# A change to a kernel

A Trainium2 kernel in raw Bass. Each change is traced through the code before it is run; then its result is given, and at the end why.

## The inputs

From the reference program:

~~~python
D_MODEL = 1024
BATCH = 1
SEQ = 256
DEPTH = 1
CHUNK = 64
GM_GROUPS = 8
GM_GROUP_DIM = D_MODEL // GM_GROUPS
GM_WIDTH = GM_GROUPS * GM_GROUP_DIM
GM_BLOCK = 128
DN_HEADS = 8
DN_DK = 128
DN_DV = 128
DN_KEY = DN_HEADS * DN_DK
DN_VAL = DN_HEADS * DN_DV
DN_CONV = 4
MOE_GROUPS = 4
MOE_EXPERTS_PER_GROUP = 8
N_EXPERTS = MOE_GROUPS * MOE_EXPERTS_PER_GROUP
MOE_TOPK = 2
D_EXPERT = D_MODEL // 2
MOE_BLOCK = 128
LN_EPS = 1e-5
RMS_EPS = 1e-6
L2_EPS = 1e-6
DEEPNORM_ALPHA = (2 * DEPTH) ** 0.25
DEEPNORM_BETA = (8 * DEPTH) ** -0.25
IN_SIZES = (2 * GM_WIDTH, 2 * DN_KEY + DN_VAL, DN_VAL, DN_HEADS, DN_HEADS, D_MODEL, D_MODEL)
IN_WIDTH = 2 * GM_WIDTH + 2 * DN_KEY + 2 * DN_VAL + 2 * DN_HEADS + 2 * D_MODEL
DEPTH_2 = 2
EPS = 1e-6
BLOCK = 128
MLA_HEADS = 8
MLA_Q_LORA = 256
MLA_KV_LORA = 128
MLA_NOPE = 64
MLA_ROPE = 32
MLA_V = 64
ROPE_BASE = 10000.0
DIL_HEADS = 8
DIL_HEAD_DIM = 64
DIL_PATTERNS = ((128, 1), (512, 4), (2048, 16))
SWA_Q_HEADS = 16
def setup_inputs(seed=0):
    out = dict(first_inputs(seed))
    for name, value in second_inputs(seed + 1).items():
        if name != "x":
            out[name + "_2"] = value
    return out
def setup_inputs(seed=0):
    import zlib
    import numpy as np
    out = dict(_drawn_inputs(seed))
    spreads = {}
    factors = {'b_in': 8.0,
     'gm_ln_g': 8.0,
     'gm_ln_b': 8.0,
     'gm_b_s': 6.979,
     'dn_norm_w': 8.0,
     'b_rg': 8.0,
     'b_re': 8.0,
     'e_q_norm_2': 7.219,
     'e_kv_norm_2': 4.369,
     'ffn_norm_2': 2.984,
     'o_sinks_2': 3.844}
    for name, (base, spread) in spreads.items():
        noise = np.random.default_rng([zlib.crc32(name.encode()), seed]).standard_normal(out[name].shape)
        drawn = base * np.exp(spread * noise) if base else spread * noise
        out[name] = __import__('jax').numpy.asarray(drawn.astype(out[name].dtype))
    for name, factor in factors.items():
        out[name] = (out[name] * factor).astype(out[name].dtype)
    return out
~~~

## The kernel

This version passes the check below. Parts that the changes do not touch are left out, as marked.

~~~python
from contextlib import ExitStack
import numpy as np
import concourse.bass as bass
from concourse import mybir
F32 = mybir.dt.float32
F16 = mybir.dt.float16
I32 = mybir.dt.int32
U32 = mybir.dt.uint32
F32R = mybir.dt.float32r
ALU = mybir.AluOpType
ACT = mybir.ActivationFunctionType
AX = mybir.AxisListType
P = 128
T = 256
NB = T // P
D = 1024
KD = D // P
HEADS = 8
CHUNK = 64
UNITS = HEADS * NB
EXPERTS = 32
GROUPS = 4
# ... lines 23 to 28 stand in the diff
D_FF = 2816
FF_BLOCKS = D_FF // P
MLA_Q, MLA_KV, NOPE, ROPE, VDIM = 256, 128, 64, 32, 64
SWA_HEADS = 16
ALPHA = 2.0 ** 0.25
# ... lines 34 to 39 left out
SLOT = 4096
PAGES = 13
PAGE = KD * T
BANK = 512
# ... lines 44 to 50 stand in the diff
ROWS = {"a_log": 0, "dt_bias": 8, "b_a": 16, "b_b": 24, "b_router": 32, "sinks": 68}
NROWS = 84
HALF = D // 2
# ... lines 54 to 60 stand in the diff
    i = np.arange(P)[:, None]
    j = np.arange(P)[None, :]
    same = i // CHUNK == j // CHUNK
    f32 = [np.eye(P), np.ones((P, P)), same & (i <= j), i < j]
    masks = [same & (i > j), same & (i <= j)]
# ... lines 66 to 72 stand in the diff
    swa = np.where((dist >= 0) & (dist < 128), -dist, NEG)
    causal = np.where(dist >= 0, 0, NEG)
    ang = np.arange(T)[None, :] * (10000.0 ** (-np.arange(0, ROPE, 2) / ROPE))[:, None]
# ... lines 76 to 87 left out
    for part in ("gm_v", "gm_u", "gate_a"):
        items += [(part, 0), (part, 1)]
    items += [("w_pa", 0), ("w_pa", 1)]
    for part in ("dn_q", "dn_k", "dn_v", "dn_z", "gate_b"):
        items += [(part, 0), (part, 1)]
    items += [("w_pb", 0), ("w_pb", 1), ("w_o", 0), ("w_o", 1)]
    before = len(items)
# ... lines 95 to 101 left out
def build(nc, io, out, phases=3):
    items, moe_first = stream_items()
    item_no = {it: n for n, it in enumerate(items)}
    with ExitStack() as ctx:
# ... lines 106 to 115 left out
        def S(name):
            name = shared(name)[0]
            if name not in sems:
                sems[name] = ctx.enter_context(nc.semaphore(name))
            return sems[name]
        def V(name, n):
            return S(name), shared(name)[1] + n
# ... lines 123 to 134 left out
        psum = ctx.enter_context(nc.psum_tensor("psum", [P, 8, BANK], F32))
# ... lines 136 to 141 left out
        def page(n, count=1):
            return pages[:, n * PAGE:(n + count) * PAGE]
# ... lines 144 to 151 left out
        def col(name, k=0):
            c = COLS[name] + k
            return cols[:, c:c + 1]
# ... lines 155 to 161 left out
        def slot(n, floats=SLOT):
            s = slot_no(n)
            return ring[:, s * SLOT:s * SLOT + floats]
        ident, ones = table("identity"), table("ones")
        full = [S(f"bank{b}_full") for b in range(8)]
        free = [S(f"bank{b}_free") for b in range(8)]
        landed = [S(f"slot{s}_landed") for s in range(SLOTS)]
        uses = [0] * 8
        place = {}
        released = {}
        def bank_of(name, use=0):
            return psum[:, place[name][0], :]
        def await_full(eng, name):
            b, n = place[name]
            eng.wait_ge(full[b], n)
            return psum[:, b, :]
        def evacuated(name):
            return free[place[name][0]], place[name][1]
        def empty(ins, name):
            ins.then_inc(free[place[name][0]], 1)
# ... lines 182 to 185 left out
        def part(name, start, size):
            return nc.alloc_sbuf_tensor_at(name, [P, size], F32R, offset=pages_at + 4 * start)[:]
# ... lines 188 to 201 left out
        mix_high = ring_part("mix_hi", MIXER_SLOTS * SLOT, SLOT)
        mix_highs = [mix_high[:, c * CHUNK_SIZE:(c + 1) * CHUNK_SIZE] for c in range(2)]
        h_part = {p_: ring_part(f"h_{p_}", (MIXER_SLOTS + 1) * SLOT + n * PAGE, PAGE).rearrange("p (k t) -> p k t", t=T)
# ... lines 205 to 210 stand in the diff
        wab_part = {p_: part(f"wab_{p_}", PAGE + n * P, P).rearrange("p (k c) -> p k c", k=KD)
                    for n, p_ in enumerate(("hi", "lo"))}
        def chunk_of(ap, c, width=256, size=CHUNK_SIZE):
# ... lines 214 to 234 left out
            def do(self, ins, name=None):
                if name is None:
                    self.n += 1
                    ins.then_inc(self.sem, 1)
                    self.last = (self.sem, self.n)
                elif name in place:
                    empty(ins, name)
                    self.last = (free[place[name][0]], place[name][1])
                else:
                    own = shared(name)[0]
                    self.counts[own] = self.counts.get(own, 0) + 1
                    ins.then_inc(S(name), 1)
                    self.last = (S(name), self.counts[own])
            def settle(self):
                self.eng.wait_ge(*self.last)
# ... lines 250 to 252 left out
        def _(pe):
            turn = [0]
            def take(name, bank=None):
                if bank is None:
                    bank = PROJ_BANKS[turn[0] % len(PROJ_BANKS)]
                    turn[0] += 1
                if uses[bank]:
                    pe.wait_ge(free[bank], uses[bank])
                uses[bank] += 1
                place[name] = (bank, uses[bank])
                return psum[:, bank, :]
            def give(ins, name):
                ins.then_inc(full[place[name][0]], 1)
# ... lines 266 to 271 left out
            def mm(o, lhsT, rhs, start, stop):
                return pe.matmul(o, lhsT, rhs, start=start, stop=stop, skip_group_check=True)
# ... lines 274 to 325 left out
            def transposes(name, srcs, bank=None):
                o = take(name, bank)
                for j, s in enumerate(srcs):
                    last = pe.transpose(o[:, j * P:(j + 1) * P], s, ident)
                give(last, name)
# ... lines 331 to 427 left out
            X, XT, Y, LT = units(5), units(4), units(9), units(12)
# ... lines 429 to 536 left out
            mm(o[0:EXPERTS, 96:97], pick[:, 0, :], ones[:, 0:1], True, False)
            give(mm(o[0:EXPERTS, 96:97], pick[:, 1, :], ones[:, 0:1], False, True), "rank")
# ... lines 539 to 545 stand in the diff
                name = f"xs{k}"
                o = take(name)
                for b in range(NB):
                    for p_ in ("hi", "lo"):
# ... lines 550 to 562 stand in the diff
                    for g in range(2):
                        last = mm(psum[g * CAP:(g + 1) * CAP, r, half * T:(half + 1) * T], xe[:, r, k, :],
# ... lines 565 to 570 left out
            def expert_y(r, w2):
                w = w2.rearrange("p (f c) -> p f c", c=D)
# ... lines 573 to 584 stand in the diff
            place["moe_base"] = tuple(base)
            with pe.Fori(0, EXPERTS // 2) as it:
                land = lambda n: pe.wait_ge(landed[slot_no(n)], it * 16 + 16 * nth_landing(n))
                for r in range(2):
                    n = moe_first + 3 * r
                    pe.wait_ge(free[r], it + base[r])
                    pe.wait_ge(*V("xe_ready", it * 2 + r + 1))
                    land(n)
                    expert_h(r, slot(n), 0).then_inc(S("w1_read"), 1)
# ... lines 594 to 653 stand in the diff
                o = take(name)
                q, k = pairs
# ... lines 656 to 683 left out
            def ffn(nm, layer):
                first = item_no[(nm, 0)]
                base = list(uses)
                for b in range(3):
                    if base[b]:
                        pe.wait_ge(free[b], base[b])
                place[nm] = tuple(base)
                def gate_up(j, steps):
# ... lines 692 to 702 left out
                    last.then_inc(full[j % 3], 1)
                def down(j, steps):
# ... lines 705 to 707 left out
                    for b in range(4):
                        if j == 0 and uses[4 + b]:
                            pe.wait_ge(free[4 + b], uses[4 + b])
                    for b in range(4):
# ... lines 712 to 715 left out
                        if end:
                            last.then_inc(full[4 + b], 1)
# ... lines 718 to 828 left out
        def _(act_e):
# ... lines 830 to 838 left out
            def act(o, i, func, name=None, **kw):
                if func in (ACT.Ln, ACT.Exp):
                    use_tables("ln_exp")
                elif func in (ACT.Silu, ACT.Gelu, ACT.Sigmoid):
                    use_tables(func)
                st.do(act_e.activation(o, i, func, **kw), name)
# ... lines 845 to 884 left out
            def spread_high(nm, dst, gain=None):
                for i in range(4):
# ... lines 887 to 889 left out
                    else:
                        for k in (2 * i, 2 * i + 1):
                            act(dst[:, k, :], v[:, k % 2 * T:(k % 2 + 1) * T], ACT.Identity, "spread_high" if k % 2 else None,
                                scale=col(gain, k))
# ... lines 894 to 998 left out
            for q4 in range(4):
                act_e.sem_inc(free[place[f"wc{q4}"][0]], 1)
# ... lines 1001 to 1035 left out
            act_e.wait_ge(*V("group_centered", 1))
            act(page(11)[:, 80:96].rearrange("p (b g) -> p b g", b=NB)[:, :, 0:GROUPS],
                page(11)[:, 80:96].rearrange("p (b g) -> p b g", b=NB)[:, :, 0:GROUPS], ACT.Exp, "group_exp")
# ... lines 1039 to 1060 stand in the diff
                    act_e.wait_ge(full[r], it + base[r] + 1)
# ... lines 1062 to 1098 stand in the diff
            if phases < 3:
                return
            def token_rstd(no, ready):
# ... lines 1102 to 1113 left out
            def attend(sec, nheads, sink=False, first_pair=None):
                for i in range(nheads // 2 + 1):
# ... lines 1116 to 1130 left out
                    if i >= 1:
# ... lines 1132 to 1138 left out
                        for h2 in range(2):
                            act_e.sem_inc(free[place[f"{sec}t{n}_{h2}"][0]], 1)
            def gate_up_high(nm, layer, j, steps):
# ... lines 1142 to 1145 left out
                act_e.activation(gu_part["hi"][j % 2], slot(n)[:, 0:gu_size], ACT.Copy).then_inc(S("gu_high"), 1)
            def ffn(nm, layer, next_pairs=None):
                silu_buf = page(2)[:, 1280:2048].rearrange("p (r t) -> p r t", t=T)
                def one(j, steps):
# ... lines 1150 to 1154 left out
                    act_e.activation(down_part["hi"][j % 2], src, ACT.Copy).then_inc(S("down_high"), 1)
# ... lines 1156 to 1158 left out
                    act_e.activation(silu_buf[:, j % 3, :], psum[:, j % 3, 0:T], ACT.Silu).then_inc(S(f"{nm}_silu"), 1)
# ... lines 1160 to 1191 left out
            for k in range(2):
                act(page(9)[:, 1024 + k * T:1024 + (k + 1) * T], v[:, k * T:(k + 1) * T], ACT.Identity, "cqT" if k else None,
                    scale=col("q_norm", k))
# ... lines 1195 to 1253 left out
        def _(ve):
            st = Steps(ve, "dve_step")
            do, settle = st.do, st.settle
            def bc(ap, axis, shape):
                return ap.unsqueeze(axis).broadcast_to(shape)
# ... lines 1259 to 1270 left out
            def layer_stats(n):
# ... lines 1272 to 1277 left out
                ve.sem_inc(S("layer_stats"), 1)
# ... lines 1279 to 1324 left out
            do(ve.tensor_tensor(wab_part["lo"], ab[:, 0:P].rearrange("p (k c) -> p k c", k=KD), wab_part["hi"], ALU.subtract),
               "wab_split")
# ... lines 1327 to 1330 left out
            for n in range(4):
                b_, n_ = place[f"gm_v{n}"]
# ... lines 1333 to 1348 left out
            for n in range(4):
                v = await_full(ve, f"spatial{n}")
                b_, n_ = place[f"gm_u{n}"]
# ... lines 1352 to 1358 left out
            for part, off in (("gate_a", 0), ("gate_a_", 2)):
                for n in range(2):
                    b_, n_ = place[f"{part}{n}"]
# ... lines 1362 to 1422 left out
            for q4 in range(4):
# ... lines 1424 to 1433 left out
                b_, n_ = place[f"L_t{q4}"]
# ... lines 1435 to 1476 left out
            for c in range(T // CHUNK):
# ... lines 1478 to 1490 left out
                if c < T // CHUNK - 1:
                    if c > 0:
                        b_, n_ = place[f"o{c}"]
# ... lines 1494 to 1509 left out
            b_, n_ = place["o3"]
# ... lines 1511 to 1532 left out
            def residual(alpha, names, stats, first_pair=None):
                for n, name in enumerate(names):
                    if first_pair is not None and n < 2:
                        split_low(first_pair + n + 1)
                    v = await_full(ve, name)
                    h = piece(tm(0), n)
                    if alpha is None:
                        do(ve.tensor_tensor(h, h, v, ALU.add), name)
                    else:
                        do(ve.scalar_tensor_tensor(h, h, alpha, v, ALU.mult, ALU.add), name)
                    settle()
                    stats(n)
# ... lines 1545 to 1549 left out
            r11 = page(11)
# ... lines 1551 to 1568 left out
            iota = page(10)[:, KD * 36:KD * 36 + ASSIGN]
# ... lines 1570 to 1601 left out
            eh = lambda s: r11[:, 320 + 64 * s:384 + 64 * s].rearrange("p (b e) -> p b e", b=NB)
# ... lines 1603 to 1608 left out
            v = await_full(ve, "rank")
# ... lines 1610 to 1612 left out
            do(ve.tensor_copy(starts[0:1, EXPERTS:EXPERTS + 1], r11[0:1, 252:253]))
            do(ve.tensor_copy(r11[:, 576:640], v[:, 0:64]), "rank")
            v = await_full(ve, "start")
# ... lines 1616 to 1631 stand in the diff
                do(ve.tensor_scalar(onehot[:, b, :], iota, pos(0, b), None, ALU.is_equal))
            settle()
# ... lines 1634 to 1704 stand in the diff
                return
            attn = lambda n: page(10)[:, n * SPAN:(n + 1) * SPAN]
# ... lines 1707 to 1765 left out
            def gate_up_low(nm, j, steps):
                steps.step(ve, "gu_high", j)
                ve.tensor_tensor(gu_part["lo"][j % 2], slot(item_no[(nm, 0)] + j)[:, 0:gu_size],
                                 gu_part["hi"][j % 2], ALU.subtract).then_inc(S("gu_split"), 1)
            def ffn(nm, layer, next_pairs=None):
                base = place[nm]
                silu_buf = page(2)[:, 1280:2048].rearrange("p (r t) -> p r t", t=T)
                def one(j, steps):
# ... lines 1774 to 1776 left out
                    ve.tensor_tensor(down_part["lo"][j % 2], slot(item_no[(nm, 0)] + j)[:, gu_size:gu_size + down_size],
                                     down_part["hi"][j % 2], ALU.subtract).then_inc(S("down_split"), 1)
                    j3 = j % 3
                    ve.wait_ge(S(f"{nm}_silu"), steps.at(j + 1, 6))
                    ve.tensor_tensor(hidden[:, j3, :], silu_buf[:, j3, :], psum[:, j3, T:2 * T], ALU.mult).then_inc(free[j3], 1)
# ... lines 1782 to 1784 left out
                    ve.tensor_copy(hidden_part["hi"][:, j3, :], hidden[:, j3, :]).then_inc(S("hidden_high"), 1)
                    steps.step(ve, "hidden_high", j)
                    ve.tensor_tensor(hidden_part["lo"][:, j3, :], hidden[:, j3, :], hidden_part["hi"][:, j3, :],
                                     ALU.subtract).then_inc(S("hidden_split"), 1)
# ... lines 1789 to 1874 left out
        def _(pool):
# ... lines 1876 to 1896 left out
            for q4 in range(4):
                b_, n_ = place[f"qk{q4}"]
                pool.wait_ge(full[b_], n_)
            per_token(v3(3), v3(7), ab[:, 96:112], "kbg_ready")
            st.settle()
            per_token(v3(7), v3(7), ab[:, 112:128], "kdec_ready")
            if phases >= 2:
# ... lines 1904 to 1913 stand in the diff
                with pool.Fori(0, EXPERTS // 2) as it:
                    for r in range(2):
                        start = pool.value_load(starts[0:1, bass.ds(it * 2 + r, 1)], min_val=0, max_val=ASSIGN)
                        pool.wait_ge(full[r], it + base[r])
                        pool.tensor_copy(xe[:, r, :, :], xs[:, :, bass.ds(start, CAP)]).then_inc(S("xe_ready"), 1)
                most = pool.value_load(starts[0:1, EXPERTS:EXPERTS + 1], min_val=0, max_val=T)
                pool.wait_ge(full[0], base[0] + EXPERTS // 2)
                with pool.If(most > CAP):
# ... lines 1922 to 1929 stand in the diff
        def _(sp):
            for b in range(NB):
# ... lines 1932 to 1944 left out
            def await_slot(n):
                if n < moe_first:
                    if n >= MIXER_SLOTS:
                        sp.wait_ge(*released[n - MIXER_SLOTS])
                elif n >= moe_first + SLOTS:
                    sp.wait_ge(*released[n - SLOTS])
                elif slot_no(n) < MIXER_SLOTS:
                    sp.wait_ge(*released[max(m for m in range(moe_first) if slot_no(m) == slot_no(n))])
                else:
                    b, nth = place["w_o3" if slot_no(n) == MIXER_SLOTS else "gate_b_1"]
                    sp.wait_ge(full[b], nth)
            def load(n, name, i):
# ... lines 1957 to 1959 left out
                sp.dma_start(slot(n, floats), src).then_inc(landed[slot_no(n)], 16)
# ... lines 1961 to 1967 left out
            b_, n_ = place["o3"]
            sp.wait_ge(full[b_], n_)
            sp.dma_start(page(10)[:, 0:N_ROUTER], io["router"]).then_inc(S("router_landed"), 16)
            sp.dma_start(page(12), io["ln1"][0:1, :].partition_broadcast(P)).then_inc(S("router_landed"), 16)
            if phases >= 2:
                for r in range(2):
                    for x, name in enumerate(("w1", "w3", "w2")):
                        n = moe_first + 3 * r + x
                        await_slot(n)
                        sp.dma_start(slot(n), io[name][r]).then_inc(landed[slot_no(n)], 16)
                b_, n_ = place["xs7"]
                sp.wait_ge(full[b_], n_)
                sp.dma_start(page(1), io["ln2"][0:1, :].partition_broadcast(P)).then_inc(S("ln2_landed"), 16)
                base = place["moe_base"]
                with sp.Fori(1, EXPERTS // 2) as it:
                    for r in range(2):
                        n = moe_first + 3 * r
                        sp.wait_ge(*V("w1_read", it * 2 + r - 1))
                        src = expert_src("w1", it * 2 + r)
                        sp.dma_start(slot(n), src).then_inc(landed[slot_no(n)], 16)
# ... lines 1988 to 1994 stand in the diff
                most = sp.value_load(starts[0:1, EXPERTS:EXPERTS + 1], min_val=0, max_val=T)
                with sp.If(most > CAP):
# ... lines 1997 to 2007 stand in the diff
                    if items[n] == ("ffn1", 4):
                        sp.wait_ge(*V("swa_o_ready", SWA_HEADS // 2))
                        sp.dma_start(page(10)[:, 0:D], io["final"][0:1, :].partition_broadcast(P)).then_inc(S("final_landed"), 16)
            if phases == 3:
                for n in range(4):
                    sp.wait_ge(*V("final_tokens", n + 1))
                    b, half = n % NB, n // NB
                    sp.dma_start(out[b * P:(b + 1) * P, half * HALF:(half + 1) * HALF], piece(tm(11), n)).then_inc(S("stored"), 16)
# ... lines 2016 to 2026 left out
def ab_stage(ve, st, S, ab, row, await_full, bc):
# ... lines 2028 to 2046 left out
def lay_out(inputs, tables, iota):
# ... lines 2048 to 2052 left out
    cols = np.concatenate([
        blocks(f["gm_ln_g"]), blocks(f["gm_ln_b"]),
        blocks(f["attn_norm_2"][0]), blocks(f["attn_norm_2"][1]), blocks(f["ffn_norm_2"][0]),
# ... lines 2056 to 2062 stand in the diff
    swap = lambda w: np.concatenate([w[..., ROPE // 2:], w[..., :ROPE // 2]], axis=-1)
    kr = e_in[:, 384:416]
    e_in = np.concatenate([e_in[:, 0:416], swap(kr), e_in[:, 416:]], axis=1)
# ... lines 2066 to 2081 left out
    def experts(w):
# ... lines 2083 to 2113 left out
~~~

## The check

Each version is built for the chip and then run in the instruction-level simulator with its race detector on. The run must end, and the outputs must be finite and agree with the reference within bounds. A version can fail by a data race, a semaphore race, a deadlock, NaN or inf, wrong values, a read of memory that it has not written, or a refusal by the build. The simulator fills memory that was never written with NaN and refuses most reads of bytes that still belong to an earlier tile.

## Change 1, to the kernel above

~~~diff
--- before.py
+++ after.py
@@ -23,6 +23,7 @@
 FE = 512
 CAP = 64
 MAX_PASSES = T // CAP
+BUILT = MAX_PASSES - 1
 ASSIGN = 2 * T
 SORTED = ASSIGN + MAX_PASSES * CAP
 LORA = 448
@@ -44,7 +45,7 @@
 COLS = {}
 _at = 0
 for _name, _n in (("gm_g", 8), ("gm_b", 8), ("att0", 8), ("att1", 8), ("ffn0", 8), ("ffn1", 8), ("b_in", 64), ("conv", 96), ("dn_norm", 1), ("q_norm", 2),
-                  ("kv_norm", 1), ("eps5", 1), ("eps6", 1), ("qscale", 1)):
+                  ("kv_norm", 1), ("eps5", 1), ("eps6", 1), ("qscale", 1), ("zero", 1), ("tokno", 2)):
     COLS[_name] = _at
     _at += _n
 NCOLS = _at
@@ -54,7 +55,7 @@
 CHUNK_SIZE = SLOT // 2
 TABLES = ("identity", "ones", "cumulate", "before")
 MASKS = ("strict_low", "incl_up", "first", "first_t", "level2", "level4", "level8", "level16", "level32")
-N_ROUTER = KD * 36 + ASSIGN + 64
+N_ROUTER = KD * 36 + ASSIGN + 64 + P
 SPAN = P + T
 NCONST = len(TABLES) * P + NCOLS + NROWS
 def shape_tables():
@@ -66,7 +67,7 @@
     level = lambda s: (i // (2 * s) == j // (2 * s)) & (i // s % 2 == 1) & (j // s % 2 == 0)
     masks += [level(1), level(1).T] + [level(s) for s in (2, 4, 8, 16, 32)]
     experts = np.arange(EXPERTS)
-    iota = np.concatenate([np.arange(ASSIGN), experts, experts // (EXPERTS // GROUPS)])
+    iota = np.concatenate([np.arange(ASSIGN), experts, experts // (EXPERTS // GROUPS), np.arange(P) % CAP])
     dist = np.concatenate([i - j, i - j + P, i - j], axis=1)
     mult = sum(((dist >= 0) & (dist <= w) & (dist % r == 0)).astype(int) for w, r in ((128, 1), (512, 4), (2048, 16)))
     dil = np.where(mult > 0, -dist, NEG)
@@ -205,6 +206,13 @@
                   for n, p_ in enumerate(("hi", "lo"))}
         htm = {p_: part(f"htm_{p_}", n * PAGE, PAGE).rearrange("p (b c) -> p b c", b=NB) for p_, n in (("hi", 1), ("lo", 5))}
         onehot = part("onehot", 8 * PAGE, NB * ASSIGN).rearrange("p (b s) -> p b s", b=NB)
+        y_part = {p_: part(f"y_{p_}", 8 * PAGE + n * 2 * HALF, 2 * HALF).rearrange("p (r c) -> p r c", r=2)
+                  for n, p_ in enumerate(("hi", "lo"))}
+        spots = part("spots", 9 * PAGE + 2 * T, 2 * T).rearrange("p (r t) -> p r t", r=2)
+        actT = page(9)[:, 0:2 * T].rearrange("p (r s) -> p r s", r=2)
+        slot_table = page(11)[:, 1536:1536 + MAX_PASSES * 64].rearrange("p (c n) -> p c n", c=MAX_PASSES)
+        slot_rows = page(11)[:, 1024:1536].rearrange("p (s b n) -> p s b n", s=2, b=NB)
+        slot_vals = page(11)[:, 768:1024].rearrange("p (s b n) -> p s b n", s=2, b=NB)
         split_pairs = []
         page_high = {n: part(f"w_hi{n}", n * PAGE, PAGE) for n in (1, 2, 3, 4, 5)}
         page_part = {n: part(f"in{n}", n * PAGE, PAGE).rearrange("p (k t) -> p k t", t=T) for n in (1, 2, 3, 4, 6, 8, 9)}
@@ -539,7 +547,9 @@
             pe.wait_ge(*V("counts_spread", 1))
             o = take("start", 5)
             give(mm(o[:, 0:EXPERTS], page(11)[0:EXPERTS, 640:640 + P], table("before")[0:EXPERTS, 0:EXPERTS], True, True), "start")
-            gated = page(8)[:, NB * ASSIGN:2 * NB * ASSIGN].rearrange("p (b s) -> p b s", b=NB)
+            for n in range(4):
+                o = take(f"acc{n}", 4 + n)
+                mm(o, ident, col("zero").broadcast_to([P, HALF]), True, False)
             pe.wait_ge(*V("onehot_ready", NB))
             pe.wait_ge(*V("htm_low", 4))
             for k in range(KD):
@@ -550,13 +560,15 @@
                         last = mm(o, htm[p_][:, b, k * P:(k + 1) * P], onehot[:, b, :], b == 0 and p_ == "hi",
                                   b == NB - 1 and p_ == "lo")
                 give(last, name)
-            pe.wait_ge(*V("gated_ready", NB))
-            for b in range(NB):
-                transposes(f"gt{b}", [gated[:, b, s * P:(s + 1) * P] for s in range(4)])
+            def slot_products(o):
+                for s in range(2):
+                    for b in range(NB):
+                        last = mm(o[:, 0:64], slot_rows[:, s, b, :], slot_vals[:, s, b, :], s + b == 0, s + b == 2)
+                return last
+            pe.wait_ge(*V("slot_parts", 1))
+            give(slot_products(take("slots")), "slots")
             xe = page(9)[:, 1024:2048].rearrange("p (r k s) -> p r k s", r=2, k=KD)
             act = page(10)[:, 1536:2048].rearrange("p (r s) -> p r s", r=2)
-            actT = page(8)[:, 1024:1536].rearrange("p (r s) -> p r s", r=2)
-            yrow = page(8)[:, 0:1024].rearrange("p (r s) -> p r s", r=2)
             def expert_h(r, w, half):
                 w = w.rearrange("p (k c) -> p k c", k=KD)
                 for k in range(KD):
@@ -573,12 +585,15 @@
                 for f in range(FE // P):
                     for g in range(2):
                         a = (f % 2) * P + (f // 2) * CAP
-                        last = mm(psum[g * CAP:(g + 1) * CAP, 4 + r, :], actT[:, r, a:a + CAP],
+                        last = mm(psum[g * CAP:(g + 1) * CAP, 2 + r, :], actT[:, r, a:a + CAP],
                                   w[:, f, g * 512:(g + 1) * 512], f == 0, f == FE // P - 1)
                 return last
-            def expert_z(r):
-                for c in range(4):
-                    last = pe.transpose(psum[:, 6 + r, c * P:(c + 1) * P], yrow[:, r, c * P:(c + 1) * P], ident)
+            def scatter(r):
+                for p_ in ("hi", "lo"):
+                    for b in range(NB):
+                        for g in range(2):
+                            last = mm(psum[:, 4 + NB * g + b, :], spots[g * CAP:(g + 1) * CAP, r, b * P:(b + 1) * P],
+                                      y_part[p_][g * CAP:(g + 1) * CAP, r, :], False, False)
                 return last
             pe.wait_ge(*V("starts_ready", 1))
             base = list(uses)
@@ -594,60 +609,47 @@
                     land(n + 1)
                     expert_h(r, slot(n + 1), 1).then_inc(full[r], 1)
                 for r in range(2):
-                    pe.wait_ge(free[2 + r], it + base[2 + r])
+                    pe.wait_ge(free[2 + r], it * 2 + base[2 + r])
+                    scatter(r).then_inc(S("scattered"), 1)
+                for r in range(2):
                     pe.wait_ge(free[r], it + base[r] + 1)
                     expert_t(r).then_inc(full[2 + r], 1)
-                for r in range(2):
-                    pe.wait_ge(free[4 + r], it + base[4 + r])
-                    pe.wait_ge(free[2 + r], it + base[2 + r] + 1)
+                    pe.wait_ge(free[2 + r], it * 2 + base[2 + r] + 1)
                     land(moe_first + 3 * r + 2)
-                    expert_y(r, slot(moe_first + 3 * r + 2)).then_inc(full[4 + r], 1)
-                for r in range(2):
-                    pe.wait_ge(free[6 + r], it + base[6 + r])
-                    pe.wait_ge(free[4 + r], it + base[4 + r] + 1)
-                    expert_z(r).then_inc(full[6 + r], 1)
-            for b in range(8):
-                uses[b] += EXPERTS // 2
+                    expert_y(r, slot(moe_first + 3 * r + 2)).then_inc(full[2 + r], 1)
             for r in range(2):
+                uses[r] += EXPERTS // 2
+                uses[2 + r] += EXPERTS
                 n = moe_first + 3 * (EXPERTS - 2 + r)
                 released[n] = (S("w1_read"), EXPERTS - 1 + r)
                 released[n + 1] = (full[r], uses[r])
-                released[n + 2] = (full[4 + r], uses[4 + r])
+                released[n + 2] = (full[2 + r], uses[2 + r])
+            for r in range(2):
+                pe.wait_ge(free[2 + r], uses[2 + r])
+                scatter(r).then_inc(S("scattered"), 1)
             most = pe.value_load(starts[0:1, EXPERTS:EXPERTS + 1], min_val=0, max_val=T)
-            for b in range(8):
-                pe.wait_ge(free[b], uses[b])
+            pe.wait_ge(*V("scattered", EXPERTS + 2))
             with pe.If(most > CAP):
+                for c in range(1, MAX_PASSES):
+                    pe.wait_ge(*V("more_act", c))
+                    slot_products(psum[:, 1, :]).then_inc(S("more_t"), 1)
                 pe.sem_inc(S("more_y"), 1)
                 with pe.Fori(0, EXPERTS) as e:
                     pe.wait_ge(*V("more_landed", e * 48 + 48))
-                    for c in range(MAX_PASSES):
-                        n = e * MAX_PASSES + c + 1
+                    for c in range(1, MAX_PASSES):
+                        n = e * (MAX_PASSES - 1) + c
                         pe.wait_ge(*V("more_xe", n))
                         expert_h(0, slot(0), 0)
                         expert_h(0, slot(1), 1).then_inc(S("more_h"), 1)
-                        pe.wait_ge(*V("more_act", n))
+                        pe.wait_ge(*V("more_act", n + BUILT))
                         expert_t(0).then_inc(S("more_t"), 1)
                         pe.wait_ge(*V("more_actT", n))
                         expert_y(0, slot(2)).then_inc(S("more_y"), 1)
-                        pe.wait_ge(*V("more_yrow", n))
-                        pe.wait_ge(*V("more_out", n))
-                        expert_z(0).then_inc(S("more_z"), 1)
-            ys = page(5, 3).rearrange("p (k s) -> p k s", k=KD)
-            pe.wait_ge(*V("experts_done", 1))
-            for s in range(4):
-                for half in range(2):
-                    transposes(f"y_t{s}{half}", [ys[:, 4 * half + j, s * P:(s + 1) * P] for j in range(4)])
-            ytm = page(11, 2).rearrange("p (s c) -> p s c", s=4)
-            gt = page(9)[:, 0:4 * T].rearrange("p (s t) -> p s t", t=T)
-            pe.wait_ge(*V("ytm_ready", 8))
-            pe.wait_ge(*V("gt_ready", 2))
+                        pe.wait_ge(*V("more_split", n + BUILT))
+                        scatter(0).then_inc(S("more_scattered"), 1)
+                pe.wait_ge(*V("more_scattered", EXPERTS * (MAX_PASSES - 1)))
             for n in range(4):
-                name = f"moe{n}"
-                o = take(name)
-                for s in range(4):
-                    last = mm(o, gt[:, s, n % NB * P:(n % NB + 1) * P], ytm[:, s, n // NB * HALF:(n // NB + 1) * HALF],
-                              s == 0, s == 3)
-                give(last, name)
+                pe.sem_inc(full[4 + n], 1)
             if phases < 3:
                 return
             def score(name, pairs):
@@ -1039,22 +1041,15 @@
             act_e.wait_ge(*V("top_diff", 1))
             act(page(11)[:, 240:242], page(11)[:, 240:242], ACT.Exp, "top_exp")
             for k in range(KD):
-                if k % 2 == 0:
-                    v = await_full(act_e, f"xs{k}")
-                    act(page(2, 3).rearrange("p (k s) -> p k s", k=KD)[:, k, 0:ASSIGN], v, ACT.Copy, f"xs{k}")
+                v = await_full(act_e, f"xs{k}")
+                act(page(2, 3).rearrange("p (k s) -> p k s", k=KD)[:, k, 0:ASSIGN], v, ACT.Copy, f"xs{k}")
             act_e.wait_ge(*st.last)
-            act_e.wait_ge(*V("xs_odd", 4))
             act_e.sem_inc(S("xs_ready"), KD)
-            for b in range(NB):
-                v = await_full(act_e, f"gt{b}")
-                act(page(9)[:, 0:4 * T].rearrange("p (s t) -> p s t", t=T)[:, :, b * P:(b + 1) * P],
-                    v.rearrange("p (s t) -> p s t", s=4), ACT.Copy, f"gt{b}")
-            act_e.wait_ge(*st.last)
-            act_e.sem_inc(S("gt_ready"), 2)
             silu = page(10)[:, 1024:1536].rearrange("p (r s) -> p r s", r=2)
             base = place["moe_base"]
-            actT = page(8)[:, 1024:1536].rearrange("p (r s) -> p r s", r=2)
-            yrow = page(8)[:, 0:1024].rearrange("p (r s) -> p r s", r=2)
+            def y_high(r, gate):
+                return act_e.activation(y_part["hi"][:, r, :], psum[:, 2 + r, :], ACT.Identity, scale=gate)
+            act_e.wait_ge(*V("slots_ready", 1))
             use_tables(ACT.Silu)
             with act_e.Fori(0, EXPERTS // 2) as it:
                 for r in range(2):
@@ -1062,37 +1057,29 @@
                     act_e.wait_ge(free[r], it + base[r])
                     act_e.activation(silu[:, r, :], psum[:, r, 0:T], ACT.Silu).then_inc(S("silu_ready"), 1)
                 for r in range(2):
-                    act_e.wait_ge(full[2 + r], it + base[2 + r] + 1)
-                    act_e.wait_ge(full[4 + r], it + base[4 + r])
+                    act_e.wait_ge(full[2 + r], it * 2 + base[2 + r] + 1)
                     act_e.activation(actT[:, r, :], psum[:, 2 + r, 0:T], ACT.Copy).then_inc(free[2 + r], 1)
                 for r in range(2):
-                    act_e.wait_ge(full[4 + r], it + base[4 + r] + 1)
-                    act_e.wait_ge(full[6 + r], it + base[6 + r])
-                    act_e.activation(yrow[:, r, :], psum[:, 4 + r, :], ACT.Copy).then_inc(free[4 + r], 1)
+                    act_e.wait_ge(full[2 + r], it * 2 + base[2 + r] + 2)
+                    act_e.wait_ge(*V("scattered", it * 2 + r + 1))
+                    y_high(r, slot_table[:, 0, bass.ds(it * 2 + (EXPERTS + r), 1)]).then_inc(S("y_high"), 1)
             tables_at[0] = None
             most = act_e.value_load(starts[0:1, EXPERTS:EXPERTS + 1], min_val=0, max_val=T)
-            act_e.wait_ge(full[7], base[7] + EXPERTS // 2)
+            act_e.wait_ge(full[3], base[3] + EXPERTS)
             with act_e.If(most > CAP):
+                act_e.wait_ge(*V("more_split", BUILT))
                 with act_e.Fori(0, EXPERTS) as e:
-                    for c in range(MAX_PASSES):
-                        n = e * MAX_PASSES + c + 1
+                    for c in range(1, MAX_PASSES):
+                        n = e * (MAX_PASSES - 1) + c
                         act_e.wait_ge(*V("more_h", n + 1))
                         act_e.activation(silu[:, 0, :], psum[:, 0, 0:T], ACT.Silu).then_inc(S("more_silu"), 1)
-                        act_e.wait_ge(*V("more_t", n))
+                        act_e.wait_ge(*V("more_t", n + BUILT))
                         act_e.activation(actT[:, 0, :], psum[:, 2, 0:T], ACT.Copy).then_inc(S("more_actT"), 1)
                         act_e.wait_ge(*V("more_y", n + 1))
-                        act_e.activation(yrow[:, 0, :], psum[:, 4, :], ACT.Copy).then_inc(S("more_yrow"), 1)
+                        y_high(0, slot_table[:, c, bass.ds(e + EXPERTS, 1)]).then_inc(S("more_high"), 1)
             if phases >= 3:
                 act_e.wait_ge(*V("experts_done", 1))
                 act_e.dma_start(page(10), io["c_attn"]).then_inc(S("attn_tables"), 16)
-            for s in range(4):
-                for half in range(2):
-                    v = await_full(act_e, f"y_t{s}{half}")
-                    if half == 0:
-                        act(page(11, 2)[:, s * D:s * D + 512], v, ACT.Copy, f"y_t{s}{half}")
-            act_e.wait_ge(*st.last)
-            act_e.wait_ge(*V("ytm_odd", 4))
-            act_e.sem_inc(S("ytm_ready"), 8)
             if phases >= 3:
                 split_high(MIXER_PAIRS + 2)
             layer_rstd(2)
@@ -1616,16 +1603,17 @@
             do(ve.tensor_copy(starts[0:1, 0:EXPERTS], v[0:1, 0:EXPERTS]))
             settle()
             ve.sem_inc(S("starts_ready"), 1)
-            where = r11[:, 576:640].rearrange("p (b e) -> p b e", b=NB)
-            do(ve.tensor_tensor(where, where, bc(v[:, 0:EXPERTS], 1, [P, NB, EXPERTS]), ALU.add), "start")
+            ranks = r11[:, 576:640].rearrange("p (b e) -> p b e", b=NB)
+            where = r11[:, 448:512].rearrange("p (b e) -> p b e", b=NB)
+            found = lambda s: r11[:, 1024 + 64 * s:1088 + 64 * s].rearrange("p (b e) -> p b e", b=NB)
+            do(ve.tensor_tensor(where, ranks, bc(v[:, 0:EXPERTS], 1, [P, NB, EXPERTS]), ALU.add), "start")
             settle()
             for s in range(2):
-                do(ve.tensor_tensor(eh(s), eh(s), where, ALU.mult))
+                do(ve.tensor_tensor(found(s), eh(s), where, ALU.mult))
             settle()
             for s in range(2):
-                do(ve.tensor_reduce(r11[:, 224 + 2 * s:226 + 2 * s], eh(s), AX.X, ALU.add))
-            settle()
-            gated = page(8)[:, NB * ASSIGN:2 * NB * ASSIGN].rearrange("p (b s) -> p b s", b=NB)
+                do(ve.tensor_reduce(r11[:, 224 + 2 * s:226 + 2 * s], found(s), AX.X, ALU.add))
+            settle()
             pos = lambda s, b: r11[:, 224 + 2 * s + b:225 + 2 * s + b]
             gate = lambda s, b: r11[:, 246 + 2 * s + b:247 + 2 * s + b]
             for b in range(NB):
@@ -1634,71 +1622,85 @@
             for b in range(NB):
                 do(ve.scalar_tensor_tensor(onehot[:, b, :], iota, pos(1, b), onehot[:, b, :], ALU.is_equal, ALU.add),
                    "onehot_ready")
+            for s in range(2):
+                do(ve.tensor_tensor(found(s), eh(s), ranks, ALU.mult))
             ve.wait_ge(*V("top_exp", 1))
             do(ve.tensor_scalar(r11[:, 242:244], r11[:, 240:242], 1.0, None, ALU.add))
             settle()
+            rank = lambda s, b: r11[:, 228 + 2 * s + b:229 + 2 * s + b]
+            for s in range(2):
+                do(ve.tensor_reduce(r11[:, 228 + 2 * s:230 + 2 * s], found(s), AX.X, ALU.add))
             do(ve.reciprocal(r11[:, 244:246], r11[:, 242:244]))
             settle()
             do(ve.tensor_tensor(r11[:, 246:248], r11[:, 244:246], two(2), ALU.mult))
             settle()
             do(ve.tensor_tensor(r11[:, 248:250], r11[:, 246:248], r11[:, 240:242], ALU.mult))
             settle()
-            spare = r11[:, 1024:1536]
-            for b in range(NB):
-                do(ve.tensor_scalar(gated[:, b, :], iota, pos(0, b), gate(0, b), ALU.is_equal, ALU.mult))
-                do(ve.tensor_scalar(spare, iota, pos(1, b), gate(1, b), ALU.is_equal, ALU.mult))
-                settle()
-                do(ve.tensor_tensor(gated[:, b, :], gated[:, b, :], spare, ALU.add), "gated_ready")
-                settle()
-            for k in range(1, KD, 2):
-                v = await_full(ve, f"xs{k}")
-                do(ve.tensor_copy(page(2, 3).rearrange("p (k s) -> p k s", k=KD)[:, k, 0:ASSIGN], v), f"xs{k}")
-            settle()
-            ve.sem_inc(S("xs_odd"), 4)
+            slot_iota = page(10)[:, KD * 36 + ASSIGN + 64:N_ROUTER]
+            for s in range(2):
+                for b in range(NB):
+                    do(ve.tensor_scalar(slot_vals[:, s, b, 0:EXPERTS], eh(s)[:, b, :], col("tokno", b), None, ALU.mult))
+                    do(ve.tensor_scalar(slot_vals[:, s, b, EXPERTS:64], eh(s)[:, b, :], gate(s, b), None, ALU.mult))
+            def slot_row(c, s, b):
+                return ve.tensor_scalar(slot_rows[:, s, b, :], slot_iota, rank(s, b), -float(c * CAP), ALU.subtract, ALU.is_equal)
+            def slot_tokens(c, v):
+                return ve.tensor_scalar(slot_table[:, c, 0:EXPERTS], v[:, 0:EXPERTS], -1.0, None, ALU.add)
+            def slot_gates(c, v):
+                return ve.tensor_copy(slot_table[:, c, EXPERTS:64], v[:, EXPERTS:64])
+            for s in range(2):
+                for b in range(NB):
+                    do(slot_row(0, s, b), "slot_parts" if s + b == 2 else None)
+            v = await_full(ve, "slots")
+            do(slot_tokens(0, v))
+            do(slot_gates(0, v), "slots")
+            settle()
+            ve.sem_inc(S("slots_ready"), 1)
             silu = page(10)[:, 1024:1536].rearrange("p (r s) -> p r s", r=2)
             acts = page(10)[:, 1536:2048].rearrange("p (r s) -> p r s", r=2)
-            ys = page(5, 3).rearrange("p (k s) -> p k s", k=KD)
             base = place["moe_base"]
-            def place_output(r, start):
-                return ve.tensor_copy(ys.rearrange("p (g c) s -> p g c s", g=2)[:, :, :, bass.ds(start, CAP)],
-                                      psum[:, 6 + r, :].rearrange("p (c g s) -> p g c s", c=4, g=2))
+            def spread_slots(r, tokens):
+                return ve.tensor_scalar(spots[:, r, :], iota[:, 0:T], tokens, None, ALU.is_equal)
+            def y_low(r, gate):
+                return ve.scalar_tensor_tensor(y_part["lo"][:, r, :], psum[:, 2 + r, :], gate, y_part["hi"][:, r, :],
+                                               ALU.mult, ALU.subtract)
             with ve.Fori(0, EXPERTS // 2) as it:
                 for r in range(2):
                     ve.wait_ge(*V("silu_ready", it * 2 + r + 1))
-                    ve.wait_ge(full[2 + r], it + base[2 + r])
+                    ve.wait_ge(full[2 + r], it * 2 + base[2 + r])
                     ve.tensor_tensor(acts[:, r, :], silu[:, r, :], psum[:, r, T:2 * T], ALU.mult).then_inc(free[r], 1)
                 for r in range(2):
-                    start = ve.value_load(starts[0:1, bass.ds(it * 2 + r, 1)], min_val=0, max_val=ASSIGN)
-                    ve.wait_ge(full[6 + r], it + base[6 + r] + 1)
-                    if r:
-                        ve.wait_ge(free[6], it + base[6] + 1)
-                    else:
-                        ve.wait_ge(free[7], it + base[7])
-                    place_output(r, start).then_inc(free[6 + r], 1)
-            st.last = (free[7], base[7] + EXPERTS // 2)
+                    ve.wait_ge(*V("scattered", it * 2 + r + 1))
+                    spread_slots(r, slot_table[:, 0, bass.ds(it * 2 + r, 1)])
+                for r in range(2):
+                    ve.wait_ge(*V("y_high", it * 2 + r + 1))
+                    y_low(r, slot_table[:, 0, bass.ds(it * 2 + (EXPERTS + r), 1)]).then_inc(free[2 + r], 1)
+            st.last = (free[3], base[3] + EXPERTS)
             settle()
             most = ve.value_load(starts[0:1, EXPERTS:EXPERTS + 1], min_val=0, max_val=T)
             with ve.If(most > CAP):
-                ve.sem_inc(S("more_out"), 1)
+                for c in range(1, MAX_PASSES):
+                    for s in range(2):
+                        for b in range(NB):
+                            row_ready = slot_row(c, s, b)
+                    row_ready.then_inc(S("more_act"), 1)
+                    ve.wait_ge(*V("more_t", c))
+                    slot_tokens(c, psum[:, 1, :])
+                    slot_gates(c, psum[:, 1, :]).then_inc(S("more_split"), 1)
+                ve.wait_ge(*V("more_split", BUILT))
                 with ve.Fori(0, EXPERTS) as e:
-                    start = ve.value_load(starts[0:1, bass.ds(e, 1)], min_val=0, max_val=ASSIGN)
-                    for c in range(MAX_PASSES):
-                        n = e * MAX_PASSES + c + 1
+                    for c in range(1, MAX_PASSES):
+                        n = e * (MAX_PASSES - 1) + c
                         ve.wait_ge(*V("more_silu", n))
                         ve.tensor_tensor(acts[:, 0, :], silu[:, 0, :], psum[:, 0, T:2 * T], ALU.mult).then_inc(S("more_act"), 1)
-                        ve.wait_ge(*V("more_z", n))
-                        ve.wait_ge(*V("more_out", n))
-                        place_output(0, start + c * CAP).then_inc(S("more_out"), 1)
-                ve.wait_ge(*V("more_out", EXPERTS * MAX_PASSES + 1))
+                        ve.wait_ge(*V("more_y", n + 1))
+                        spread_slots(0, slot_table[:, c, bass.ds(e, 1)])
+                        ve.wait_ge(*V("more_high", n))
+                        y_low(0, slot_table[:, c, bass.ds(e + EXPERTS, 1)]).then_inc(S("more_split"), 1)
+                ve.wait_ge(*V("more_split", EXPERTS * (MAX_PASSES - 1) + BUILT))
             do(ve.memset(ab[:, 0:1], 0.0), "experts_done")
-            for s in range(4):
-                v = await_full(ve, f"y_t{s}1")
-                do(ve.tensor_copy(page(11, 2)[:, s * D + 512:(s + 1) * D], v), f"y_t{s}1")
-            settle()
-            ve.sem_inc(S("ytm_odd"), 4)
             if phases >= 3:
                 split_low(MIXER_PAIRS + 2)
-            residual(ALPHA, [f"moe{n}" for n in range(4)], layer_stats)
+            residual(ALPHA, [f"acc{n}" for n in range(4)], layer_stats)
             ve.wait_ge(*V("ln2_landed", 16))
             layer_norm("ln2", 2, tm(1))
             if phases < 3:
@@ -1904,10 +1906,14 @@
                 for n in range(4):
                     pool.wait_ge(*V("htm_high", n + 1))
                     st.do(pool.tensor_tensor(piece(htm["lo"], n), piece(tm(0), n), piece(htm["hi"], n), ALU.subtract), "htm_low")
-                st.do(pool.memset(page(2, 3).rearrange("p (k s) -> p k s", k=KD)[:, :, ASSIGN:SORTED], 0.0), "xs_tail")
+                st.do(pool.memset(page(2, 3).rearrange("p (k s) -> p k s", k=KD)[:, :, ASSIGN:SORTED], 0.0))
+                b_, n_ = place["xs7"]
+                pool.wait_ge(full[b_], n_)
+                for ap in (y_part["hi"], y_part["lo"], spots):
+                    st.do(pool.memset(ap.bitcast(F32), 0.0))
                 xs = page(2, 3).rearrange("p (k s) -> p k s", k=KD)
                 xe = page(9)[:, 1024:2048].rearrange("p (r k s) -> p r k s", r=2, k=KD)
-                pool.wait_ge(*V("xs_tail", 1))
+                st.settle()
                 pool.wait_ge(*V("xs_ready", KD))
                 pool.wait_ge(*V("starts_ready", 1))
                 base = place["moe_base"]
@@ -1922,8 +1928,8 @@
                     pool.sem_inc(S("more_h"), 1)
                     with pool.Fori(0, EXPERTS) as e:
                         start = pool.value_load(starts[0:1, bass.ds(e, 1)], min_val=0, max_val=ASSIGN)
-                        for c in range(MAX_PASSES):
-                            pool.wait_ge(*V("more_h", e * MAX_PASSES + c + 1))
+                        for c in range(1, MAX_PASSES):
+                            pool.wait_ge(*V("more_h", e * (MAX_PASSES - 1) + c))
                             pool.tensor_copy(xe[:, 0, :, :], xs[:, :, bass.ds(start + c * CAP, CAP)])\
                                 .then_inc(S("more_xe"), 1)
         @block.sync
@@ -1988,7 +1994,7 @@
                         sp.wait_ge(full[r], it + base[r])
                         src = expert_src("w3", it * 2 + r)
                         sp.dma_start(slot(n + 1), src).then_inc(landed[slot_no(n + 1)], 16)
-                        sp.wait_ge(full[4 + r], it + base[4 + r])
+                        sp.wait_ge(full[2 + r], it * 2 + base[2 + r])
                         src = expert_src("w2", it * 2 + r)
                         sp.dma_start(slot(n + 2), src).then_inc(landed[slot_no(n + 2)], 16)
                 sp.wait_ge(*V("starts_ready", 1))
@@ -1997,11 +2003,11 @@
                     for n in range(moe_first + 3 * EXPERTS - SLOTS, moe_first + 3 * EXPERTS):
                         sp.wait_ge(*released[n])
                     with sp.Fori(0, EXPERTS) as e:
-                        sp.wait_ge(*V("more_y", e * MAX_PASSES + 1))
+                        sp.wait_ge(*V("more_y", e * (MAX_PASSES - 1) + 1))
                         for s, name in enumerate(("w1", "w3", "w2")):
                             src = expert_src(name, e)
                             sp.dma_start(slot(s), src).then_inc(S("more_landed"), 16)
-                    sp.wait_ge(*V("more_y", EXPERTS * MAX_PASSES + 1))
+                    sp.wait_ge(*V("more_y", EXPERTS * (MAX_PASSES - 1) + 1))
             if phases >= 3:
                 for n in range(moe_first + 3 * EXPERTS, len(items)):
                     load(n, *items[n])
@@ -2056,7 +2062,8 @@
         blocks(f["ffn_norm_2"][1]), blocks(main), blocks(f["dn_conv_w"][0]),
         blocks(f["dn_norm_w"]), blocks(f["e_q_norm_2"]), blocks(f["e_kv_norm_2"]),
         np.full((P, 1), 1e-5, np.float32), np.full((P, 1), 1e-6, np.float32),
-        np.full((P, 1), -0.5 * np.log(float(P)), np.float32)], axis=1)
+        np.full((P, 1), -0.5 * np.log(float(P)), np.float32), np.zeros((P, 1), np.float32),
+        np.stack([np.arange(P) + 1, np.arange(P) + P + 1], axis=1).astype(np.float32)], axis=1)
     rows = np.concatenate([f["dn_a_log"][0], f["dn_dt_bias"][0], b_in[ab0:ab0 + 16], f["b_rg"][0], f["b_re"][0],
                            f["o_sinks_2"][0]])[None, :]
     e_in = f["e_w_in_2"][0]
~~~

### Trace

1. Hunks, in order.
 - Constants: `BUILT = 3`; columns `zero` and `tokno`; 128 more router values (`np.arange(P) % CAP`).
 - Buffers: `y_part` on page 8, `spots` and `actT` on page 9, `slot_vals`, `slot_rows` and `slot_table` on page 11.
 - PE setup: banks 4-7 are taken as `acc0..3` and seeded with zero; `slots` product replaces the `gt` transposes.
 - PE loop: `expert_y` goes to bank 2+r; `scatter` replaces `expert_z`; final transposes and `moe` matmuls go; overflow runs passes 1-3.
 - Scalar: all `xs` copies, `y_high`; `gt`, `yrow`, `ytm` copies go.
 - Vector: `found`, `where`, ranks, slot table, `spread_slots`, `y_low`; `gated` and `place_output` go.
 - Pool: memsets of the new parts; overflow counts. Sync: `w2` wait on `full[2 + r]`, overflow counts. `lay_out`: three columns.

2. Constants. `N_ROUTER` is 288+512+64+128 = 992; `slot_iota` is 864..992 and `silu` starts at 1024, so no overlap. COLS ends `qscale, zero, tokno`, and `lay_out` appends zeros [P,1] then a [P,2] stack in that order. Space grows by 12 bytes a partition in the columns.

3. Page overlaps. `y_hi` is page 8 at 0..1024, over `onehot`; `y_lo` is 1024..2048. Does the memset hit `onehot` while PE reads it? Pool waits `full` of `xs7`, the last matmul group on `onehot`. `actT` 0..512, `spots` 512..1024 and `xe` 1024..2048 share page 9 without overlap. On page 11: `where` 448..512, `ranks` 576..640, `slot_vals` 768..1024, `slot_rows` 1024..1536, `slot_table` 1536..1792. `found` at 1024..1152 shares `slot_rows`, but the second reduce and several `settle()` calls precede `slot_row`. `rank` takes columns 228..231; the definition of `two`, whose `two(2)` is read after that write, is left out.

4. Seed. `mm(o, ident, col("zero").broadcast_to([P, HALF]), True, False)` writes each whole bank with start, so by the Trainium skill's PSUM page the bits of all four quadrants and 512 columns are set. Each later `False, False` matmul adds. Does any later start matmul hit banks 4-7? `xs` and `slots` use `PROJ_BANKS`, whose value is left out; the printed loop writes only banks 0-3 with start. Before the seed, `start` on bank 5 is freed by `do(..., "start")`, which waits nothing later on PE.

5. Slot table arithmetic. `slot_row` gives (iota - rank) == -64c, so rank = slot + 64c. The matmul over tokens gives token+1 or gate per expert; `-1.0` turns an empty slot into token -1. Each (expert, rank) belongs to one token, because start+rank was the unique sorted position. `eh` is no longer overwritten, since products go to `found`. Start is at s+b == 0 and stop at s+b == 2, true only for the first and last of four. Empty slots have gate 0 and an all-zero row in `spots`. The result is sound.

6. Handover of the table. `"slot_parts" if s + b == 2` increments once, on the last vector write; earlier rows and `slot_vals` come earlier in that strict-FIFO queue, and several prior settles cover `gate` and `rank`. Does in-queue order suffice for the three preceding rows? The final write can end only after they have passed the same pipe. The Trainium skill warns that the pipe's emptying is no visibility fence for a following same-engine read; here the reader is PE behind the last row's semaphore. `slot_gates` increments the bank's free, `settle()` waits it, then `slots_ready` lets Scalar read.

7. First trip, it=0. PE runs `expert_h` for r=0,1 after `xe_ready`. Pool's `st.settle()` before its first copy covers the zero memsets, so scatter reads zeros in `spots` and both `y_part`s rather than unwritten or `onehot` bytes. `free[2+r] >= base` holds; `scattered` becomes 1, 2. Vector multiplies, frees bank r; PE `expert_t` sets full to base+1; Scalar copies `actT`, free base+1; PE `expert_y`, full base+2. Scalar `y_high` waits base+2 and `scattered >= r+1`; Vector `spread_slots` waits the same; `y_low` waits `y_high >= r+1` and raises free to base+2.

8. Middle trip, it=7. Top: `free[2+r] >= base+14`, which is trip 6's `y_low`; scatter adds expert 12+r; `scattered` reaches 15, 16. `spread_slots` waits 15+r, so no spot is overwritten before its read. `expert_t` overwrites bank 2+r after that free. The `actT` copy waits full base+15, beyond the last `expert_y` at base+14, so `actT` may be rewritten. `acts` waits full base+14. Last trip ends at base+32, then the trailing scatters make 34, the awaited `EXPERTS + 2`.

9. Can two producers satisfy one wait on `free[2 + r]`? Scalar's increment and Vector's increment alternate through PE: copy, `expert_y`, `full`, `y_high`, `y_low`, then the next `expert_t`. Every increment is ordered with the other, and no wait is ambiguous. `full[2 + r]` and `scattered` are PE only.

10. PSUM in scatter. g selects partitions 0-63 or 64-127, two row tiles. Outputs go to `4 + NB * g + b`: g=0 uses banks 4,5 and g=1 uses 6,7. The Trainium skill forbids different row tiles in one bank at one time; here a bank always sees the same row tile. Bank n is token block n % 2 and half n // 2, which matches `residual`'s `piece(tm(0), n)` as the removed `moe{n}` did. Lhs and rhs share partition ranges and are both F32R.

11. New operands. `y_high` takes a PSUM input with a [P,1] scale; `y_low` has one PSUM and one SBUF tensor plus a pointer scalar; `spread_slots` reads page 10's iota. All are legal by engine. The scalar column comes from a loop register through `bass.ds`, with indices 0..31 and 32..63 inside 64; the Trainium skill does not say whether the builder limits such pointers. Pool memsets only SBUF.

12. Overflow. Vector builds c=1..3: `more_act` 1..3, PE `more_t` 1..3, `more_split` 1..3. Bank 1 for c+1 is written after `more_act` c+1, queued behind the two reads of c. Expert e, pass c: n = 3e+c. First n=1: `more_h` 2, `more_act` 4, `more_t` 4, `more_actT` 1, `more_y` 2, `more_high` 1, `more_split` 4, `more_scattered` 1. Last n=96: `more_y` 97 and `more_split` 99, equal to the closing waits. Does `y_high` for n overwrite a part still being scattered? It waits `more_y` n+1, and matmuls complete in program order, so scatter n-1 is done.

13. Tail. `experts_done` can fire while the last scatters read pages 8 and 9. The attention table DMA goes to page 10, whose iota, `silu` and `acts` readers are finished. `split_high(MIXER_PAIRS + 2)` also runs then; its target is left out. `residual` waits `full[4 + n]`, raised by PE after `scattered` 34 or 96 overflow scatters, and frees `acc{n}`, which the next `take` of that bank waits on.

14. Sync. From it=1 `w2` reload waits full base+2it, the preceding `expert_y`. `released` uses base+32. Both match; the removed `gt`, `ytm`, `xs_odd`, `xs_tail` waits leave with their producers.

15. Weighing: no printed line gives a fault. The riskiest access is the first scatter, reading `y_part` and `spots` before any expert fills them; Pool's memsets followed by `st.settle()` and `xe_ready` close it. The remaining doubt is the hidden `two`, `PROJ_BANKS`, the split target and register-indexed scalars. The forecast is a pass.

Verdict before the run: it passes the check (chance of passing: 73 in 100).

### Result

The version passed the check. It also gave the right result on a Trainium2 chip.

## Why change 1 passed

A near version was refused by the build:

~~~text
AssertionError: memset: ap has dtype dt.float32r, which MEMSET cannot write (the compiler back end fails NEFF generation with NCC_IXCG864, an ISA check); memset a float32 bitcast of the access pattern instead, ap.bitcast(dt.float32), which fills it with the constant's float32 bits (a float32r matmul truncates the low 12 mantissa bits of whatever the tile holds)
  line 2117, in kernel: build(nc, io, out, phases)
  line 1875, in build: @block.gpsimd
  line 1912, in _: st.do(pool.memset(ap, 0.0), "first_zero")
~~~

From that version to this one (the hunks that bear on the fault; 7 others are left out):

~~~diff
--- before.py
+++ after.py
@@ -1906,12 +1907,12 @@
                     pool.wait_ge(*V("htm_high", n + 1))
                     st.do(pool.tensor_tensor(piece(htm["lo"], n), piece(tm(0), n), piece(htm["hi"], n), ALU.subtract), "htm_low")
-                st.do(pool.memset(page(2, 3).rearrange("p (k s) -> p k s", k=KD)[:, :, ASSIGN:SORTED], 0.0), "xs_tail")
+                st.do(pool.memset(page(2, 3).rearrange("p (k s) -> p k s", k=KD)[:, :, ASSIGN:SORTED], 0.0))
                 b_, n_ = place["xs7"]
                 pool.wait_ge(full[b_], n_)
                 for ap in (y_part["hi"], y_part["lo"], spots):
-                    st.do(pool.memset(ap, 0.0), "first_zero")
+                    st.do(pool.memset(ap.bitcast(F32), 0.0))
                 xs = page(2, 3).rearrange("p (k s) -> p k s", k=KD)
                 xe = page(9)[:, 1024:2048].rearrange("p (r k s) -> p r k s", r=2, k=KD)
-                pool.wait_ge(*V("xs_tail", 1))
+                st.settle()
                 pool.wait_ge(*V("xs_ready", KD))
                 pool.wait_ge(*V("starts_ready", 1))
~~~

The place where the change could most easily have broken is Pool's first write to `y_part` and `spots`. `part(...)` allocates them as F32R. The loop `for ap in (y_part["hi"], y_part["lo"], spots):` has to zero them, because the first `scatter` reads them before any expert has filled them. `st.do(pool.memset(ap.bitcast(F32), 0.0))` keeps this legal.

The near version has the same loop with `st.do(pool.memset(ap, 0.0), "first_zero")`, and the build stops on that line: MEMSET cannot write dt.float32r, and a float32 bitcast must be filled instead. The rule comes from the message. Zero has the same bits in both types, so the contents stay as intended.

Order is kept by `st.settle()`, which follows the last memset and precedes the copies that raise `xe_ready`, for which PE waits before `scatter`. `pool.wait_ge(full[b_], n_)` for `xs7` keeps the zeros behind PE's last read of `onehot`.

The two versions also differ in the seven hunks left out and in `xs_tail` giving way to `settle`. The near version was refused before any of that could act: not run.

The trace in hindsight. The forecast was right. Steps 7 and 3 decided it: zeros come before the first scatter and after the last `onehot` read. Step 11 says the operands are "legal by engine" and checks only memory for Pool; it never tests MEMSET on F32R, the point where the near version failed.

Step 7, "Vector `spread_slots` waits the same", is false: it waits only for `scattered` at `it * 2 + r + 1`, not for `full[2 + r]`. Step 14, "`xs_tail` waits leave with their producers", is false: that memset stays, unnamed, and `st.settle()` replaces the wait.

The result settles the register-indexed scalars for the build. `two`, `PROJ_BANKS` and the split target in steps 3, 4 and 13 rested on left-out lines; no failure came from them. Whether the overflow branch ran is not shown.

To carry over. When a change zeroes a float32r tile with memset, check the dtype of the access pattern given to MEMSET: it cannot be float32r, and a float32 bitcast, as the message puts it, serves instead. Then check that a wait orders the zeros before the first matmul that reads them.
